# A change to a kernel

A Trainium2 kernel in raw Bass. Each change is traced through the code before it is run; then its result is given, and at the end why.

## The inputs

From the reference program:

~~~python
D_MODEL = 1024
BATCH = 1
SEQ = 256
DEPTH = 2
CHUNK = 64
Q_BLOCK = 128
N_A_LAYERS = DEPTH // 2
N_B_LAYERS = DEPTH - N_A_LAYERS
EPS = 1e-6
NEG = -1e30
A_HEADS = 16
A_HEAD_DIM = D_MODEL // A_HEADS
IDX_HEADS = 8
IDX_DIM = 64
TOPK_MAX = 256
A_IN_COLS = A_HEADS * A_HEAD_DIM + 2 * A_HEAD_DIM + IDX_HEADS * IDX_DIM + IDX_DIM + IDX_HEADS
N_BUCKETS = 32
MAX_DISTANCE = 128
B_HEADS = 16
QK_NOPE = 64
QK_ROPE = 32
QK_DIM = QK_NOPE + QK_ROPE
V_DIM = 64
KV_LORA = 256
Q_LORA = 384
ROPE_THETA = 10000.0
D_FF = 4 * D_MODEL
DEPTH_2 = 1
MLSTM_HEADS = 4
MLSTM_HEAD_DIM = D_MODEL // MLSTM_HEADS
MLSTM_WIDTH = MLSTM_HEADS * MLSTM_HEAD_DIM
MLSTM_CONV = 4
MLSTM_CHUNK = 128
ATTN_GROUPS = ((128, 1), (512, 4), (2048, 16))
ATTN_HEADS_PER_GROUP = 8
ATTN_HEAD_DIM = 64
ATTN_N_GROUPS = len(ATTN_GROUPS)
ATTN_HEADS = ATTN_N_GROUPS * ATTN_HEADS_PER_GROUP
ATTN_WIDTH = ATTN_HEADS * ATTN_HEAD_DIM
ATTN_OUT = ATTN_HEADS_PER_GROUP * ATTN_HEAD_DIM
ATTN_BLOCK = 128
def setup_inputs(seed=0):
    out = dict(first_inputs(seed))
    for name, value in second_inputs(seed + 1).items():
        if name != "x":
            out[name + "_2"] = value
    return out
def setup_inputs(seed=0):
    import zlib
    import numpy as np
    out = dict(_drawn_inputs(seed))
    spreads = {}
    factors = {'a_q_norm': 8.0,
     'a_k_norm': 8.0,
     'kv_norm': 8.0,
     'kv_lora_norm': 8.0,
     'k_norm': 8.0,
     'b_attn_norm': 8.0,
     'b_q_lora_norm': 8.0,
     'b_q_norm': 8.0,
     'norm_mix_g_2': 8.0,
     'conv_b_2': 200.0,
     'mlstm_norm_g_2': 47.006,
     'norm_ffn_g_2': 6.544,
     'rel_bias_2': 2.9,
     'norm_final_g_2': 20.171}
    for name, (base, spread) in spreads.items():
        noise = np.random.default_rng([zlib.crc32(name.encode()), seed]).standard_normal(out[name].shape)
        drawn = base * np.exp(spread * noise) if base else spread * noise
        out[name] = __import__('jax').numpy.asarray(drawn.astype(out[name].dtype))
    for name, factor in factors.items():
        out[name] = (out[name] * factor).astype(out[name].dtype)
    return out
~~~

## The kernel

This version passes the check below. Parts that the changes do not touch are left out, as marked.

~~~python
from contextlib import ExitStack
import math
import numpy as np
import concourse.bass as bass
from concourse import mybir
F32 = mybir.dt.float32
F32R = mybir.dt.float32r
BF16 = mybir.dt.bfloat16
ALU = mybir.AluOpType
ACT = mybir.ActivationFunctionType
AX = mybir.AxisListType.X
P = 128
SEQ = 256
NB = SEQ // P
D = 1024
KT = D // P
# ... lines 17 to 27 left out
D_FF = 4096
STEP = 256
# ... lines 30 to 38 left out
V_LKV, V_LQ, V_ML, V_AQ, V_AK, V_BK, V_BQ, V_CB = 56, 58, 61, 69, 70, 71, 72, 73
V_CW = 89
V_ROWS = V_CW + 64
N_RAW, N_SPLIT = 2, 3
SLOT = 2048
# ... lines 44 to 81 left out
def program(nc, t):
# ... lines 83 to 85 left out
    def sem(name):
        return ctx.enter_context(nc.semaphore(name))
    with ctx:
# ... lines 89 to 91 left out
        wlo = [sb(f"wlo{i}", [P, SLOT], F32R) for i in range(N_SPLIT)]
        hres = sb("hres", [P, NB, D])
# ... lines 94 to 123 left out
        def area(at, *dims, rows=P):
            n = int(np.prod(dims))
            v = arena[0:rows, at:at + n]
# ... lines 127 to 131 left out
        junk = area(2048, NB, D)
# ... lines 133 to 135 left out
        def plan(name, events):
            s = sem(name)
# ... lines 138 to 141 left out
        chunks = []
        def add(name, loads, n, lo="pool", down=None):
            chunks.append({"name": name, "loads": loads, "n": n, "lo": lo, "down": down})
            return len(chunks) - 1
# ... lines 146 to 149 left out
        def cols(name, w, c0, n, k=KT, lo="pool"):
            add(name, [(0, k, n, 0, n, w[:, :, c0:c0 + n])], k * n, lo)
        def rows(name, w, k0, k, n, lo="pool", down=None):
            add(name, [(0, k, n, 0, n, w[:, k0:k0 + k, :])], k * n, lo, down)
# ... lines 154 to 156 left out
        cols("qi0", w_in, A_QI, 256, lo="dve")
        cols("qi1", w_in, A_QI + 256, 256, lo="dve")
# ... lines 159 to 161 left out
                    SLOT, "dve" if j == half == 0 else "pool")
        for j in range(4):
            rows(f"wo{j}", kview(t["a_w_o"][0]), 2 * j, 2, D, lo="dve" if j == 3 else "pool")
        up = [kview(t["mlp_w_up"][i]) for i in range(2)]
        down = [kview(t["mlp_w_down"][i]) for i in range(2)]
        first_of = {}
        def mlp_chunks(i):
            first_of[f"mlp{i}"] = len(chunks)
            n = D_FF // STEP
            seq = [("u", 0)]
            for p in range(n - 1):
                seq += [("u", p + 1), ("d", p)]
            seq.append(("d", n - 1))
# ... lines 175 to 181 stand in the diff
        dkv = kview(t["w_dkv"])
        wdq = kview(t["b_w_dq"][0])
        for half in range(2):
            add(f"dq{'ab'[half]}", [(0, 4, 384, 0, 384, wdq[:, 4 * half:4 * half + 4, :])], 4 * 384, ("dve", "pool")[half])
        for half in range(2):
            add(f"dkv{'ab'[half]}", [(0, 4, 288, 0, 288, dkv[:, 4 * half:4 * half + 4, :])], 4 * 288, ("pool", "dve")[half])
        wuq, wukv = kview(t["b_w_uq"][0]), kview(t["w_ukv"])
        cols("uq0", wuq, 0, 384, k=3)
        cols("ukv0", wukv, 0, 1024, k=2, lo="dve")
        cols("ukv1", wukv, 1024, 1024, k=2)
        for j in range(1, 4):
            cols(f"uq{j}", wuq, 384 * j, 384, k=3)
        for j in range(4):
            rows(f"bo{j}", kview(t["b_w_o"][0]), 2 * j, 2, D)
# ... lines 196 to 204 left out
        for tile in range(8):
# ... lines 206 to 208 left out
            cols(f"{'qm' if tile < 4 else 'km'}{tile % 4}", w_in2, (C_Q if tile < 4 else C_K) + 256 * (tile % 4), 256, lo="dve")
        for name, j in [("qa", 4), ("qa", 5), ("ka", 0)] + [("qa", j) for j in range(4)] + [("ka", j) for j in range(1, 6)]:
            cols(f"{name}{j}", w_in2, (C_QA if name == "qa" else C_KA) + 256 * j, 256, lo="dve")
        for j in range(3):
            for _ in halves_of("va", j, C_VA):
                pass
        for j in range(8):
            cols(f"g{j}", w_in2, C_G + 256 * j, 256, lo="dve")
        for j in range(4):
            cols(f"pa{j}", kview(t["w_proj_a_2"][0]), 256 * j, 256, lo="dve")
        for j in range(2):
            cols(f"pb{j}", kview(t["w_proj_b_2"][0]), 512 * j, 512, k=4, lo="dve")
        for j in range(4):
            rows(f"co{j}", kview(t["w_out_2"][0]), 2 * j, 2, D, lo="dve")
        wg, wu, wd = kview(t["w_gate_2"][0]), kview(t["w_up_2"][0]), kview(t["w_down_2"][0])
        first_of["ffn"] = len(chunks)
        NF = D_FF2 // STEP
        seq = [("g", 0), ("u", 0)]
        for p in range(NF - 1):
            seq += [("g", p + 1), ("u", p + 1), ("d", p)]
        seq.append(("d", NF - 1))
        for x, (kind, j) in enumerate(seq):
            lo = "pool" if x < 2 else "dve"
            if kind == "d":
                rows(f"ffn.d{j}", wd, 2 * j, 2, D, down=(2, j))
            else:
                cols(f"ffn.{kind}{j}", wg if kind == "g" else wu, STEP * j, STEP, lo=lo)
        NC = len(chunks)
        index = {c["name"]: n for n, c in enumerate(chunks)}
        raw_sem = [sem(f"weights_landed{i}") for i in range(N_RAW)] + [sem(f"down_weights_landed{i}") for i in range(2)]
# ... lines 239 to 249 stand in the diff
        n_ring, at_split, turn_of = 0, N_SPLIT - 1, None
        for c in range(NC):
            chunk = chunks[c]
            if chunk["down"]:
                raw_of[c] = N_RAW + chunk["down"][1] % 2
            else:
                raw_of[c] = first_raws[c] if c < len(first_raws) else latent_raws.get(chunk["name"], n_ring % N_RAW)
                n_ring += 1
                high[c] = n_ring
                name = chunk["name"]
                if name == "ffn.g0":
                    turn_of = at_split + 1
                if name.startswith("ffn."):
                    j = int(name[5:])
                    at_split = (turn_of + ((0 if j == 0 else 2) if name[4] == "g" else (j + 1) % 2)) % N_SPLIT
                else:
                    at_split = (at_split + 1) % N_SPLIT
# ... lines 267 to 273 stand in the diff
            count[raw_of[c]] += 16 * len(chunk["loads"])
            landed[c] = count[raw_of[c]]
        chunk_done = {}
        step_sem = sem("chunk_read")
        steps = [0]
        def along(values, i):
            d = values[1] - values[0]
            assert all(b - a == d for a, b in zip(values, values[1:])), values
            return i * d + values[0]
        full_sem = [sem(f"bank{b}_full") for b in range(8)]
        read_sem = [sem(f"bank{b}_read") for b in range(8)]
        uses = [0] * 8
# ... lines 286 to 295 left out
        HI = sem("activation_high_ready")
# ... lines 297 to 309 left out
        s_const = sem("constants_landed")
        s_ident = sem("identity_landed")
        s_first = sem("first_weights_landed")
        plan("first_weights_high_ready", ["A.first"])
        s_vrow_pool = sem("vectors_landed_by_gpsimd")
        s_ones = sem("vector_rows_cleared")
        s_gain = sem("first_gain_landed")
        s_tab_const = sem("table_constants_landed")
        s_x = [sem(f"x_landed{b}") for b in range(NB)]
        s_tab = sem("tables_stored")
        s_skew = sem("bias_rows_shifted")
        s_toep_a = sem("bias_landed_a")
        s_toep = [sem(f"bias_landed{i}") for i in range(2)]
        s_out = sem("output_stored")
        s_fing = sem("final_gain_landed")
        act_step = sem("act_step")
        dve_step = sem("dve_step")
        pool_step = sem("pool_step")
# ... lines 328 to 388 left out
        up_full, half_done = sem("mlp_up_full"), sem("mlp_half_copied")
        sum_done = sem("mlp_halves_summed")
        sq_done, hhi_done, hlo_done = sem("mlp_square_done"), sem("mlp_high_done"), sem("mlp_low_done")
        down_done = sem("mlp_down_done")
        gu_full, silu_done = sem("ffn_gate_up_full"), sem("ffn_silu_done")
        gate_scaled = sem("ffn_gate_scaled")
        down_steps = {2: NF}
        hidden_step = sem("hidden_sums_step")
        hidden_high, hidden_low = sem("hidden_high_ready"), sem("hidden_low_ready")
        down_sum = sem("down_weight_sums_step")
        down_high_raw, down_high_sum = sem("down_weight_high_ready"), sem("down_sum_high_ready")
        down_low_raw, down_low_sum = sem("down_weight_low_ready"), sem("down_sum_low_ready")
        seven_done = sem("down_seven_read")
# ... lines 402 to 409 left out
        NM = D_FF // STEP
# ... lines 411 to 416 left out
        lrow_a, lrow_c = area(14608, 512, rows=16), area(19472, 512, rows=24)
        one_hot_a, one_hot_c = area(15632, 512, rows=32), area(18448, 512, rows=32)
        off_c = area(18960, 512, rows=24)
        casts = area(19984, 2, P)
        relb = area(20240, 64, rows=32)
# ... lines 422 to 427 left out
        C = {"qa": area(0, 12, SEQ), "ka": area(3072, 12, SEQ), "qk": area(6144, 16, SEQ),
# ... lines 429 to 431 left out
             "gT": area(16392, 2, SEQ, rows=M_HEADS), "g": area(16904, 4, SEQ, rows=M_HEADS),
# ... lines 433 to 437 left out
        neg_row = area(16904 + 2 * SEQ, SEQ + P, rows=M_HEADS)
        ones4 = area(18184, SEQ, rows=M_HEADS)
# ... lines 440 to 442 left out
        raw_bufs = [raw[0][:, :], raw[1][:, :], down_raw[:, 0:SLOT], area(16384, SLOT),
# ... lines 444 to 450 left out
        fin_g = area(19456, D)
        fin = area(10240, NB, D)
# ... lines 453 to 507 left out
        def _(pe):
# ... lines 509 to 516 left out
            def weights(c):
                pe.wait_ge(lo_sem[chunks[c]["lo"]], low[c])
            def slot(c, k, n):
                v = [w[split_of[c]][:, 0:k * n].rearrange("p (k n) -> p k n", n=n) for w in (whi, wlo)]
# ... lines 521 to 525 left out
            def feature_major(name, x, b, n=256, kt=KT, ready=None, between=None):
# ... lines 527 to 529 left out
                for nt in range(n // P):
# ... lines 531 to 542 left out
                    elif between:
# ... lines 544 to 558 left out
            def down_products(c, xh, xl, start, stop, closing, skip=False, banks=(0, 1, 2, 3), quarters=(0, 1, 2, 3)):
                hi, lo = slot(c, 2, D)
# ... lines 561 to 654 left out
            def seven_products(s, p, order, loop=None, start=False, closing=None, part=None):
                def count(at):
                    return along([at(x) for x in loop[0]], loop[1]) if loop else at(p)
# ... lines 658 to 670 left out
            def four_products(s, n):
# ... lines 672 to 674 left out
                wh, wl = [w[p % 2][:, 0:2 * D].rearrange("p (k n) -> p k n", n=D) for w in (down_hi, down_lo)]
# ... lines 676 to 684 left out
            def mlp(i):
                n, tag = f"M{i}", ("wo", "bo")[i]
                c0, b0 = first_of[f"mlp{i}"], i * NM
# ... lines 688 to 690 left out
                def up_step(c, s_count, lo_count, j2, tiles=None):
                    pe.wait_ge(lo_sem[chunks[c]["lo"]], lo_count)
                    if s_count is not None:
                        pe.wait_ge(sum_done, s_count)
                    hi, lo = slot(c, KT, STEP)
# ... lines 696 to 701 left out
                def down_step(c, h_count, lo_count, j3, start, last):
                    pe.wait_ge(lo_sem[chunks[c]["lo"]], lo_count)
# ... lines 704 to 712 left out
                up_step(c0, None, low[c0], 0, first_tiles(n, tag))
                for b in range(4):
                    open_bank(names[b], b)
                chunk_done[c0] = (up_full, b0 + 1)
                for p in range(NM - 1):
                    cu, cd = turn(p)
                    chunk_done[cu] = (up_full, b0 + p + 2)
                    chunk_done[cd] = (down_done, i * (NM - 1) + p + 1)
                chunk_done[c0 + 2 * NM - 1] = full[names[3]]
                for p in range(3):
                    cu, cd = turn(p)
                    up_step(cu, b0 + p if p else None, low[cu], (p + 1) % 2)
                    down_step(cd, b0 + p + 1, low[cd], p % 3, p == 0, False)
                with pe.Fori(0, 2) as r:
                    for q in range(6):
                        ps_ = [3 + 6 * y + q for y in range(2)]
                        cu, cd = turn(ps_[0])
                        up_step(cu, along([b0 + p for p in ps_], r),
                                along([low[turn(p)[0]] for p in ps_], r), q % 2)
                        down_step(cd, along([b0 + p + 1 for p in ps_], r),
                                  along([low[turn(p)[1]] for p in ps_], r), q % 3, False, False)
                c = c0 + 2 * NM - 1
                down_step(c, b0 + NM, low[c], (NM - 1) % 3, False, True)
# ... lines 736 to 790 left out
            for _ in range(8):
# ... lines 792 to 813 left out
            for part in range(2):
                if part:
                    pe.wait_ge(hi_sem, high[c])
# ... lines 817 to 926 left out
            mlp(0)
# ... lines 928 to 1061 left out
            mlp(1)
# ... lines 1063 to 1121 left out
            out = open_bank("C.cols", 3)
# ... lines 1123 to 1126 left out
            close_bank(ins, "C.cols")
# ... lines 1128 to 1245 left out
            def wide_step(name, b, lo_count, free, tiles=None):
                c = index[f"ffn.{name}"]
                pe.wait_ge(lo_sem[chunks[c]["lo"]], lo_count)
                if free is not None:
                    pe.wait_ge(*free)
                hi, lo = slot(c, KT, STEP)
# ... lines 1252 to 1259 left out
            wide_step("g0", 4, low[c0], None, first_tiles("F", "co"))
            wide_step("u0", 6, low[c0 + 1], None)
# ... lines 1262 to 1266 left out
            wide_step("g1", 5, low[index["ffn.g1"]], None)
            wide_step("u1", 7, low[index["ffn.u1"]], None)
# ... lines 1269 to 1275 left out
            def ffn_turn(p, loop=None, closing=None, cut_at=3):
                def count(at):
                    return along([at(x) for x in loop[0]], loop[1]) if loop else at(p)
                wide_step(f"g{p + 1}", 0, count(lambda x: low[index[f"ffn.g{x + 1}"]]), (hidden_step, count(free_up)))
                seven_products(2, p, SEVEN[:cut_at], loop, False, closing, 0)
                wide_step(f"u{p + 1}", 0, count(lambda x: low[index[f"ffn.u{x + 1}"]]),
# ... lines 1282 to 1284 left out
            with pe.Fori(0, 3) as r:
                for q in range(2):
                    ps_ = [2 + 2 * y + q for y in range(3)]
                    ffn_turn(ps_[0], (ps_, r))
            ffn_turn(8)
            ffn_turn(9, None, "F", 2)
            four_products(2, "F")
        @block.sync
        def _(sp):
            for b in range(NB):
                sp.dma_start(hres[:, b, :], t["x"][0, b * P:b * P + P, :]).then_inc(s_x[b], 16)
            def load(c):
                for off, k, n, col, w, src in chunks[c]["loads"]:
                    dst = raw_bufs[raw_of[c]][:, off:off + k * n].rearrange("p (k n) -> p k n", n=n)
                    sp.dma_start(dst[:, :, col:col + w], src).then_inc(raw_sem[raw_of[c]], 16)
            def freed(cs, r=None):
# ... lines 1301 to 1306 stand in the diff
            started = set()
            def static(c):
                if c in started:
                    return
                started.add(c)
                if chunks[c]["down"] == (2, 0):
                    sp.wait_ge(*full["pb1.1"])
                if chunks[c]["down"] == (2, 1):
                    sp.wait_ge(*done["C.m3.lo"])
                if prev_raw[c] is not None:
                    freed([c])
                load(c)
            def ring(cs, view, row0, is_down, r):
# ... lines 1320 to 1323 left out
                dst = raw_bufs[raw_of[c]]
                if is_down:
                    src = view[:, bass.ds(r * (2 * dj) + 2 * j0, 2), :]
                    dst = dst.rearrange("p (k n) -> p k n", n=D)
                else:
                    src = view[:, :, bass.ds(r * (STEP * dj) + STEP * j0, STEP)]
                    dst = dst.rearrange("p (k n) -> p k n", n=STEP)
                sp.dma_start(dst, src).then_inc(raw_sem[raw_of[c]], 16)
# ... lines 1332 to 1339 left out
            while c < NC:
                name = chunks[c]["name"]
                if name in ("mlp0.u0", "mlp1.u0"):
# ... lines 1343 to 1345 left out
                    with sp.Fori(0, 4) as r:
                        for q in range(3):
                            for w in range(2):
                                turns = [c + 7 + 6 * y + 2 * q + w for y in range(4)]
                                js = [3 + 3 * y + q + (1 - w) for y in range(4)]
                                ring(turns, down[i] if w else up[i], js, w == 1, r)
                    static(c + 31)
                    c += 32
                elif name == "ffn.g0":
# ... lines 1355 to 1363 left out
                    static(NC - 1)
                    c = NC
# ... lines 1366 to 1384 left out
        def _(pool):
# ... lines 1386 to 1433 left out
            for c in range(NC):
                if chunks[c]["name"] in ("wo0", "wo1"):
                    scale_queries(int(chunks[c]["name"][2]))
                if chunks[c]["name"] == "dqb":
                    turn_tables()
                if chunks[c]["name"] == "ukv1":
                    rotate_key()
                if chunks[c]["name"] == "uq1":
                    square_queries(0)
                if chunks[c]["name"] == "uq2":
                    scale_key_rope(0)
                if chunks[c]["name"] == "bo0":
# ... lines 1446 to 1451 stand in the diff
                pool.wait_ge(hi_sem, high[c])
                step = n // 4 if chunks[c]["name"][0:2] in ("dk", "uq", "uk", "bo") else n
                for at in range(0, n, step):
                    ins = T(wlo[split_of[c]][:, at:at + step], raw_bufs[raw_of[c]][:, at:at + step],
                            f(whi[split_of[c]][:, at:at + step]), ALU.subtract)
                ins.then_inc(lo_sem["pool"], 1)
            pool.wait_ge(s_fing, 16)
            for b, half in ((0, 0), (0, 1), (1, 0)):
                pool.wait_ge(*read[f"F.res{2 * b + half}"])
                v = slice(512 * half, 512 * half + 512)
                run(T(fin[:, b, v], hres[:, b, v], fin_g[:, v], ALU.mult), done[f"Z.g{b}{half}"])
        @block.scalar
        def _(act):
            n_act = [0]
            def run(out, in_, func, then=None, **kw):
                ins = nc.scalar.activation(out, in_, func, **kw)
                if then is None:
                    n_act[0] += 1
                    then = (act_step, n_act[0])
                ins.then_inc(then[0], 1)
                act.wait_ge(*then)
            next_split = [0]
            def split_one(c, landed_value, done_pair):
                act.wait_ge(raw_sem[raw_of[c]], landed_value)
                if done_pair is not None:
# ... lines 1477 to 1482 stand in the diff
                def count(at):
                    return along([at(x) for x in loop[0]], loop[1]) if loop else at(p)
                c = down_chunk(s, p)
                if p == down_steps[s] - 1:
                    act.wait_ge(raw_sem[raw_of[c]], landed[c])
                    act.wait_ge(seven_done, sums_count(s, p - 2))
                    nc.scalar.activation(down_hi[p % 2][:, 0:SLOT], raw_bufs[raw_of[c]], ACT.Copy).then_inc(down_high_raw, 1)
                    return
                if "raw" in parts:
                    act.wait_ge(raw_sem[raw_of[c]], count(lambda x: landed[down_chunk(s, x)]))
                    if p >= 2:
                        act.wait_ge(seven_done, count(lambda x: sums_count(s, x - 2)))
                    nc.scalar.activation(down_hi[p % 2][:, 0:1536], raw_bufs[raw_of[c]][:, 512:SLOT],
                                         ACT.Copy).then_inc(down_high_raw, 1)
                if "sum" in parts:
                    act.wait_ge(down_sum, count(lambda x: 3 * sums_count(s, x)))
                    nc.scalar.activation(down_hi[p % 2][:, 1536:3584], wsum.rearrange("p a n -> p (a n)"),
                                         ACT.Copy).then_inc(down_high_sum, 1)
            def hidden_copy(s, p, loop=None):
                def count(at):
                    return along([at(x) for x in loop[0]], loop[1]) if loop else at(p)
# ... lines 1504 to 1508 left out
                nc.scalar.activation(hidden_hi[p % 2][:, v], hidden[:, v], ACT.Copy).then_inc(hidden_high, 1)
            def first_copy(n):
                act.wait_ge(*full[f"{n}.M1"])
                nc.scalar.activation(wsum[:, 0, :], psum[:, 4, :], ACT.Copy).then_inc(read[f"{n}.M1"][0], 1)
            def split_to(name_or_index):
                last = index[name_or_index] if isinstance(name_or_index, str) else name_or_index
                while next_split[0] <= min(last, NC - 1):
                    c = next_split[0]
                    if not chunks[c]["down"]:
# ... lines 1518 to 1521 left out
            def evac(name, out, func=ACT.Copy, **kw):
# ... lines 1523 to 1531 left out
            def final_norm():
                run(spare, ident[:, 0:1], ACT.Sqrt)
                for b in range(NB):
# ... lines 1535 to 1539 left out
                    run(sd[:, b:b + 1], ss4[:, 2 * b:2 * b + 1], ACT.Sqrt, done[f"Z.sd{b}"],
                        bias=ms[:, b:b + 1], scale=1.0 / D)
                act.wait_ge(*done["Z.rs1"])
                run(fin[:, 1, 512:D], fin[:, 1, 512:D], ACT.Copy, done["Z.out11"], scale=rs[:, 1:2])
                act.dma_start(t["out"][0, P:SEQ, 512:D], fin[:, 1, 512:D]).then_inc(s_out, 16)
            def late_norm(n, tag, behind_high=None):
                for k in range(KT):
# ... lines 1547 to 1551 left out
                    nc.scalar.activation(xA[:, 0, k, :], psum[:, late_bank[n][2 * (k // 4) + k % 2], at:at + 256],
                                         ACT.Copy, scale=vec(gain_of[n][0] + k)).then_inc(done[f"{n}.hi{k}"][0], 1)
# ... lines 1554 to 1559 left out
            def high(name, out, src_name):
                act.wait_ge(*full[src_name])
                run(out, bank_view(src_name, out), ACT.Copy, done[name])
            def mlp(i):
                n = f"M{i}"
                c0, b0 = first_of[f"mlp{i}"], i * NM
                split_to(c0 + 1)
                late_norm(n, ("wo", "bo")[i])
                def step(u_count, sq_count, j2, j3, splits):
                    act.wait_ge(up_full, u_count)
                    nc.scalar.activation(half_buf[:, j2, :].rearrange("p (a b) -> p a b", b=SEQ),
                                         psum[:, 4 + 2 * j2:6 + 2 * j2, SEQ:512], ACT.Copy).then_inc(half_done, 1)
                    if splits:
                        split_one(*splits[0])
                    act.wait_ge(sq_done, sq_count)
                    nc.scalar.activation(xC[:, 1024 * j3:1024 * j3 + 512], sqr_buf, ACT.Copy).then_inc(hhi_done, 1)
                    if splits:
                        split_one(*splits[1])
                def static(p):
                    a = c0 + 1 + 2 * p
                    step(b0 + p + 1, b0 + p + 1, p % 2, p % 3,
                         [(c, landed[c], chunk_done[prev_split[c]]) for c in (a + 1, a + 2)] if p < NM - 1 else None)
                for p in range(3):
                    static(p)
                with act.Fori(0, 2) as r:
                    for q in range(6):
                        ps_ = [3 + 6 * y + q for y in range(2)]
                        splits = []
                        for w in (1, 2):
                            cs = [c0 + 1 + 2 * p + w for p in ps_]
                            assert len({chunk_done[prev_split[c]][0] for c in cs}) == 1
                            splits.append((cs[0], along([landed[c] for c in cs], r),
                                           (chunk_done[prev_split[cs[0]]][0],
                                            along([chunk_done[prev_split[c]][1] for c in cs], r))))
                        step(along([b0 + p + 1 for p in ps_], r), along([b0 + p + 1 for p in ps_], r), (q + 1) % 2, q % 3, splits)
                next_split[0] = c0 + 2 * NM
                static(NM - 1)
# ... lines 1597 to 1606 left out
            for k in range(KT):
# ... lines 1608 to 1611 left out
                nc.scalar.activation(xA[:, 0, k, :], psum[:, k % 4, (k // 4) * 256:(k // 4) * 256 + 256], ACT.Copy,
                                     scale=gain_a[:, k:k + 1]).then_inc(done[f"A.hi{k}"][0], 1)
                if k == 3:
                    act.wait_ge(s_first, 32)
                    run(whi[0][:, 0:800], raw[0][:, 0:800], ACT.Copy, done["A.first"])
            act.wait_ge(raw_sem[0], landed[0])
            nc.scalar.activation(whi[0][:, 800:1600], raw[0][:, 800:1600], ACT.Copy).then_inc(hi_sem, 1)
# ... lines 1619 to 1633 left out
            def evac_a(name, out, **kw):
                act.wait_ge(*full[name])
                run(out, bank_view(name, out), ACT.Copy, read[name], **kw)
            def index_relu(h):
                act.wait_ge(*full[f"A.dots{h}"])
                v = psum[:, bank[f"A.dots{h}"], 0:384]
                run(v, v, ACT.Relu, done[f"A.relu{h}"], scale=A_DIM ** -0.5 * IDX_HEADS ** -0.5)
# ... lines 1641 to 1643 left out
            run(vecs[:, :], psum[:, bank["vecs"], 0:V_ROWS], ACT.Copy, read["vecs"])
# ... lines 1645 to 1657 left out
            def query_half(j):
                for blk in range(NB):
                    v = A["q"][:, blk, 512 * j:512 * j + 512]
                    evac_a(f"q{j}.{blk}", v, scale=rs[:, blk:blk + 1])
# ... lines 1662 to 1666 left out
            def query_turned(*tiles):
                for i in tiles:
                    evac_a(f"A.qT{i}", A["qT"][:, 2 * i:2 * i + 2, :], scale=vec(V_AQ))
# ... lines 1670 to 1672 left out
            evac_a("A.kT", A["kT"], scale=vec(V_AK))
# ... lines 1674 to 1679 left out
            def out_high(L, g):
                act.wait_ge(*full[f"{L}.oT{g}"])
                v = xA[:, 0, 2 * g:2 * g + 2, :]
                run(v, bank_view(f"{L}.oT{g}", v), ACT.Copy, done[f"{L}.oT{g}.hi"])
            def heads(L, tag, between, behind=0):
                split_at = {"A": {6: 1, 10: 2}, "B": {2: 0, 5: 1, 9: 2}}[L]
                for h in range(16):
# ... lines 1687 to 1690 left out
                    for blk, c0, w in ((0, 0, 128), (1, 128, 256)):
                        at, c = (h // 4) * 8 + blk * 4 + h % 4, (h % 4) * 2 + blk
                        if L == "A":
                            run(A["P"][:, h % 4, c0:c0 + w], A["P"][:, h % 4, c0:c0 + w], ACT.Exp,
                                done[f"A.h{h}.exp"] if blk else None, bias=mx[:, c:c + 1], scale=-1.0,
                                accum_out=den[:, at:at + 1])
                        else:
                            run(B["P"][:, h % 4, c0:c0 + w], psum[:, bank[f"B.h{h}.S"], c0:c0 + w], ACT.Exp,
                                read[f"B.h{h}.S"] if blk else None, bias=nmx[:, c:c + 1],
                                scale=hr[:, blk * 16 + h:blk * 16 + h + 1], accum_out=den[:, at:at + 1])
# ... lines 1701 to 1705 left out
            def between_a(h):
                if h == 2:
                    query_turned(2)
                if h == 4:
                    act.wait_ge(*full["tab_c"])
                    run(lrow_c, psum[0:24, bank["tab_c"], :], ACT.Copy, read["tab_c"])
# ... lines 1712 to 1716 left out
            mlp(0)
# ... lines 1718 to 1720 left out
            for g, (x, v) in enumerate(((xB, V_B), (xA, V_KV))):
                for k in range(KT):
                    if k % 4 >= 2:
                        act.wait_ge(*done[f"B.{'qk'[g]}lo{k - 2}"])
                    elif g:
# ... lines 1726 to 1729 left out
                    nc.scalar.activation(x[:, 0, k, :], psum[:, late_bank["B"][2 * (k // 4) + k % 2], at:at + 256],
                                         ACT.Copy, scale=vec(v + k)).then_inc(done[f"B.{'qk'[g]}hi{k}"][0], 1)
# ... lines 1732 to 1735 left out
            def latent_high(nt):
                act.wait_ge(*full[f"B.z{nt}"])
                run(cqT[:, 0, nt, :], psum[:, bank[f"B.z{nt}"], 0:SEQ], ACT.Copy, done[f"B.z{nt}.hi"], scale=vec(V_LQ + nt))
# ... lines 1739 to 1745 left out
            def copy_queries(j, blk):
# ... lines 1747 to 1751 left out
                run(q[:, :, 0:QK_DIM], src, ACT.Copy)
                run(q[:, :, QK_DIM:P], src[:, :, NOPE:QK_DIM], ACT.Copy, read[f"uq{j}.{blk}"])
            def keys_values(g, i):
# ... lines 1755 to 1757 left out
                run(B["v"][:, blk, 512 * g + 256 * (i % 2):512 * g + 256 * (i % 2) + 256].rearrange("p (h d) -> p h d", d=V_DIM),
                    src[:, :, NOPE:P], ACT.Copy, scale=cks[:, blk:blk + 1])
# ... lines 1760 to 1769 left out
            def keys_turned(u):
                act.wait_ge(*full[f"B.kT{u}"])
                run(B["kT"][:, 2 * u:2 * u + 2, :], bank_view(f"B.kT{u}", B["kT"][:, 0:2, :]), ACT.Copy, read[f"B.kT{u}"],
                    scale=vec(V_BK))
# ... lines 1774 to 1780 left out
            for blk in range(NB):
                act.wait_ge(*full[f"B.dkv{blk}"])
                run(B["ckv"][:, blk, :], psum[:, bank[f"B.dkv{blk}"], 0:288], ACT.Copy, done[f"B.ckv{blk}"])
            input_square(1)
            for k in range(2):
                act.wait_ge(*full[f"B.cT{k}"])
                run(ckvT[:, 0, k, :], psum[:, bank[f"B.cT{k}"], 0:SEQ], ACT.Copy, done[f"B.cT{k}.hi"], scale=vec(V_LKV + k))
# ... lines 1788 to 1822 left out
            mlp(1)
# ... lines 1824 to 1831 left out
            run(row_scale, psum[:, bank["C.rs"], 0:SEQ], ACT.Copy, read["C.rs"])
# ... lines 1833 to 1837 left out
            def token_copy(name, blocks=range(NB)):
                j = int(name[-1])
                for blk in blocks:
# ... lines 1841 to 1844 left out
                    run(out, bank_view(f"{name}.{blk}", out), ACT.Copy, read[f"{name}.{blk}"], scale=late_scale[:, blk:blk + 1])
            token_copy("vm0")
            split_to("qm1")
            for c in range(8):
# ... lines 1849 to 1859 left out
                if c == 6:
                    act.wait_ge(*read["if.0"])
                    run(C["g"][:, 0, :], C["gT"][:, 1, :], ACT.Abs)
                    run(C["g"][:, 0, :], C["g"][:, 0, :], ACT.Exp, done["C.exp"], scale=-1.0)
# ... lines 1864 to 1874 left out
            def mlstm_tail(h):
                act.wait_ge(*done[f"C.rec{h}"])
                for blk in range(NB):
                    run(C["hm"][:, blk, h * 256:h * 256 + 256], psum[:, bank[f"C.n{h}{blk}"], 0:256], ACT.Copy,
                        read[f"C.n{h}{blk}"], scale=mrec[:, blk * 4 + h:blk * 4 + h + 1],
# ... lines 1880 to 1885 left out
            act.wait_ge(*read["C.cols"])
# ... lines 1887 to 1894 left out
            for k in range(KT):
                if k % 2 == 0:
                    act.wait_ge(*full[f"C.hT{k // 2}"])
                run(xB[:, 0, k, :], psum[:, bank[f"C.hT{k // 2}"], (k % 2) * 256:(k % 2) * 256 + 256], ACT.Copy,
                    done[f"C.ya{k // 2}.hi"] if k % 2 else None, scale=vec(V_ML + k))
# ... lines 1900 to 1910 left out
            def turned_copy(h):
                act.wait_ge(*full[f"C.h{h}.T2"])
                run(C["PT1"][:, h % 2, :], psum[:, bank[f"C.h{h}.T2"], 0:384], ACT.Copy, read[f"C.h{h}.T2"])
            def out_high_c(i):
                act.wait_ge(*read[f"C.y{i}"])
                run(xC[:, 256 * i:256 * i + 256], C["y"], ACT.Copy, done[f"C.ybT{i}.hi"])
# ... lines 1917 to 1950 left out
            for k in range(4):
                act.wait_ge(*done[f"C.m{k}"])
                run(xA[:, 0, 2 * k:2 * k + 2, :].rearrange("p a b -> p (a b)"), C["m"][:, k % 2, :], ACT.Copy,
# ... lines 1954 to 1966 left out
            run(rs_row, psum[:, bank["F.rs"], 0:SEQ], ACT.Copy, read["F.rs"])
            def count(at, p, loop):
                return along([at(x) for x in loop[0]], loop[1]) if loop else at(p)
# ... lines 1970 to 1974 left out
            def split_loop(cs, r):
                pairs = [chunk_done[prev_split[c]] for c in cs]
                split_one(cs[0], along([landed[c] for c in cs], r), (pairs[0][0], along([v for _, v in pairs], r)))
            def ffn_step(p, loop=None):
# ... lines 1979 to 1981 left out
                for w in "gu":
                    if loop:
                        split_loop([index[f"ffn.{w}{x + 2}"] for x in loop[0]], loop[1])
                    elif p < NF - 2:
# ... lines 1986 to 1994 left out
            with act.Fori(0, 3) as r:
                for q in range(2):
                    ps_ = [2 + 2 * y + q for y in range(3)]
                    ffn_step(ps_[0], (ps_, r))
# ... lines 1999 to 2004 left out
        def _(dve):
# ... lines 2006 to 2015 left out
            def low_part(c, hi_value=None):
                dve.wait_ge(hi_sem, high[c] if hi_value is None else hi_value)
                n = chunks[c]["n"]
                V.tensor_tensor(wlo[split_of[c]][:, 0:n], raw_bufs[raw_of[c]][:, 0:n], f(whi[split_of[c]][:, 0:n]),
                                ALU.subtract).then_inc(lo_sem["dve"], 1)
            def low_of(name):
                low_part(index[name])
            def low_loop(cs, r):
                low_part(cs[0], along([high[c] for c in cs], r))
            def hidden_sums(s, p, loop=None):
                def step(k, ins):
                    ins.then_inc(hidden_step, 1)
                    at = [hidden_count(s, x, k) for x in (loop[0] if loop else (p,))]
                    dve.wait_ge(hidden_step, along(at, loop[1]) if loop else at[0])
                x = hidden.rearrange("p (a n) -> p a n", n=P)
                step(2, V.tensor_tensor(x[:, 6, :], x[:, 0, :], x[:, 1, :], ALU.subtract))
                step(3, V.tensor_tensor(x[:, 4:6, :], x[:, 0::6, :], x[:, 2:3, :].to_broadcast([P, 2, P]), ALU.subtract))
                V.tensor_tensor(x[:, 7, :], x[:, 3, :], x[:, 5, :], ALU.add).then_inc(hidden_step, 1)
            def weight_sums(s, p, loop=None):
                def step(k, ins):
                    ins.then_inc(down_sum, 1)
                    at = [3 * sums_count(s, x) - 3 + k for x in (loop[0] if loop else (p,))]
                    dve.wait_ge(down_sum, along(at, loop[1]) if loop else at[0])
                c = down_chunk(s, p)
                at = [landed[down_chunk(s, x)] for x in (loop[0] if loop else (p,))]
                dve.wait_ge(raw_sem[raw_of[c]], along(at, loop[1]) if loop else at[0])
                b = raw_bufs[raw_of[c]].rearrange("p (a n) -> p a n", n=512)
                step(1, V.tensor_tensor(wsum[:, 0:2, :], b[:, 0:1, :].to_broadcast([P, 2, 512]), b[:, 1:3, :], ALU.add))
                step(2, V.tensor_tensor(wsum[:, 2, :], b[:, 1, :], wsum[:, 1, :], ALU.add))
                V.tensor_tensor(wsum[:, 3, :], b[:, 3, :], wsum[:, 2, :], ALU.add).then_inc(down_sum, 1)
            def sum_low(s, p, loop=None):
                at = [sums_count(s, x) for x in (loop[0] if loop else (p,))]
                dve.wait_ge(down_high_sum, along(at, loop[1]) if loop else at[0])
                V.tensor_tensor(down_lo[p % 2][:, 1536:3584], wsum.rearrange("p a n -> p (a n)"),
                                f(down_hi[p % 2][:, 1536:3584]), ALU.subtract).then_inc(down_low_sum, 1)
            def raw_low(s, p, loop=None):
                at = [whole_count(s, x) for x in (loop[0] if loop else (p,))]
                dve.wait_ge(down_high_raw, along(at, loop[1]) if loop else at[0])
                a, n = (0, SLOT) if p == down_steps[s] - 1 else (512, 1536)
                V.tensor_tensor(down_lo[p % 2][:, 0:n], raw_bufs[N_RAW + p % 2][:, a:a + n], f(down_hi[p % 2][:, 0:n]),
                                ALU.subtract).then_inc(down_low_raw, 1)
            def hidden_rest(s, p, loop=None):
                at = [whole_count(s, x) for x in (loop[0] if loop else (p,))]
                dve.wait_ge(hidden_high, along(at, loop[1]) if loop else at[0])
# ... lines 2060 to 2062 left out
            def seven_sums(n):
                def scaled(b, half, src, scale, then=None):
                    h = hres[:, b, 512 * half:512 * half + 512]
                    run(V.scalar_tensor_tensor(h, src, scale[:, b:b + 1], h, ALU.mult, ALU.add), then)
# ... lines 2067 to 2089 left out
            def mean_square(n, b):
                dve.wait_ge(*done[f"{n}.ss{b}"])
                run(V.tensor_tensor(ms[:, b:b + 1], ss4[:, 2 * b:2 * b + 1], ss4[:, 2 * b + 1:2 * b + 2], ALU.add))
                run(V.tensor_scalar(ms[:, b:b + 1], ms[:, b:b + 1], 1.0 / D, EPS, ALU.mult, ALU.add),
                    done[f"{n}.ms{b}"] if n in ("C", "F") else None)
            def late_norm(n, tag, behind_low=None):
# ... lines 2096 to 2106 left out
                if behind_low is not None:
                    low_part(behind_low)
# ... lines 2109 to 2122 left out
            def final_norm():
                def mean(b):
                    dve.wait_ge(*done[f"Z.ss{b}"])
                    run(V.tensor_scalar(ms[:, b:b + 1], ss4[:, 2 * b + 1:2 * b + 2], 1.0 / D, EPS, ALU.mult, ALU.add),
# ... lines 2127 to 2142 left out
                run(V.tensor_tensor(fin[:, 1, 512:D], hres[:, 1, 512:D], fin_g[:, 512:D], ALU.mult))
# ... lines 2144 to 2150 left out
            def mlp(i, before_it):
                n = f"M{i}"
                late_norm(n, before_it)
                c0, b0 = first_of[f"mlp{i}"], i * NM
                def step(r_count, h_count, before, j2, j3, splits):
                    dve.wait_ge(half_done, r_count)
                    if before is not None:
                        dve.wait_ge(hlo_done, before)
                    V.tensor_tensor(sum_buf.rearrange("p (a b) -> p a b", b=SEQ), psum[:, 4 + 2 * j2:6 + 2 * j2, 0:SEQ],
                                    half_buf[:, j2, :].rearrange("p (a b) -> p a b", b=SEQ), ALU.add).then_inc(sum_done, 1)
                    dve.wait_ge(sum_done, r_count)
                    V.scalar_tensor_tensor(sqr_buf, sum_buf, 0.0, sum_buf, ALU.max, ALU.mult).then_inc(sq_done, 1)
                    if splits:
                        low_part(*splits[0])
# ... lines 2165 to 2183 stand in the diff
            dve.wait_ge(*full["gain_a"])
            run(V.tensor_copy(gain_a, bk("gain_a", 0, KT)), read["gain_a"])
            for k in range(KT):
                dve.wait_ge(*done[f"A.hi{k}"])
                ins = V.scalar_tensor_tensor(xA[:, 1, k, :], psum[:, k % 4, (k // 4) * 256:(k // 4) * 256 + 256],
                                             gain_a[:, k:k + 1], f(xA[:, 0, k, :]), ALU.mult, ALU.subtract)
                ins.then_inc((done[f"A.lo{k}"] if k < 4 else read[f"A.xT{k - 4}"])[0], 1)
            low_of("kvwi")
            low_of("qi0")
            dve.wait_ge(*full["tab_a"])
            run(V.tensor_scalar(lrow_a, bk("tab_a", 0, 512, 16), -1.0, None, ALU.mult), read["tab_a"])
# ... lines 2195 to 2197 left out
            run(V.tensor_scalar(ms, ms, 1.0 / D, EPS, ALU.mult, ALU.add), done["A.ms"])
# ... lines 2199 to 2294 left out
            def min_a(h):
                dve.wait_ge(*full[f"A.h{h}.S"])
                for blk, c0, w in ((0, 0, 128), (1, 128, 256)):
                    at = (h % 4) * 2 + blk
                    run(V.tensor_tensor_reduce(out=A["P"][:, h % 4, c0:c0 + w], in0=bk(f"A.h{h}.S", c0, c0 + w),
                                               in1=A["toep"][:, h, 256 - w:256], scale=1.0, scalar=3e38,
# ... lines 2301 to 2319 left out
            mlp(0, "wo")
# ... lines 2321 to 2343 left out
            for blk in range(NB):
                dve.wait_ge(*done[f"B.ckv{blk}"])
                for c0, c1, sums in ((0, KV_LORA, csum), (KV_LORA, 288, krs)):
                    src = bk(f"B.dkv{blk}", c0, c1)
                    run(V.tensor_tensor_reduce(out=B["lsq"][:, c0:c1], in0=src, in1=B["ckv"][:, blk, c0:c1], scale=1.0, scalar=0.0, op0=ALU.mult,
# ... lines 2349 to 2356 left out
            run(V.tensor_scalar(ms, ms, 1.0 / D, EPS, ALU.mult, ALU.add))
# ... lines 2358 to 2444 left out
            mlp(1, "bo")
# ... lines 2446 to 2450 left out
            def low_to(c):
                while next_low[0] <= min(c, index["co3"]):
                    low_part(next_low[0])
# ... lines 2454 to 2516 left out
            dve.wait_ge(*full["C.cols"])
            run(V.tensor_copy(st[:, 216:232], bk("C.cols", 0, 16)), read["C.cols"])
# ... lines 2519 to 2565 left out
            def logit_max(h):
# ... lines 2567 to 2570 left out
                run(V.tensor_tensor_reduce(out=p[:, 0:384].rearrange("p (g s) -> p g s", s=128),
                                           in0=bk(f"C.h{h}.S0", 0, 384).rearrange("p (g s) -> p g s", s=128),
                                           in1=toep.rearrange("p (g s) -> p g s", s=SEQ)[:, :, 128:256], scale=1.0,
                                           scalar=-3e38, op0=ALU.add, op1=ALU.max, accum_out=mxs[:, 0:1]), read[f"C.h{h}.S0"])
                run(V.tensor_scalar(nmx[:, at:at + 1], mxs[:, 0:1], -1.0, None, ALU.mult), done[f"C.h{h}.max0"])
                for n, (c0, w) in ((1, (0, 512)), (2, (512, 256))):
                    dve.wait_ge(*full[f"C.h{h}.S{n}"])
                    run(V.tensor_tensor_reduce(out=p[:, 384 + c0:384 + c0 + w], in0=bk(f"C.h{h}.S{n}", 0, w),
                                               in1=toep[:, c0:c0 + w], scale=1.0, scalar=-3e38, op0=ALU.add,
# ... lines 2580 to 2648 left out
            low_part(c0 + 3)
            dve.wait_ge(*read["F.rs"])
            def count(at, p, loop):
                return along([at(x) for x in loop[0]], loop[1]) if loop else at(p)
# ... lines 2653 to 2667 left out
            def ffn_step(p, loop=None, begun=False):
# ... lines 2669 to 2678 left out
                for w in "gu":
                    if loop:
                        low_loop([index[f"ffn.{w}{x + 2}"] for x in loop[0]], loop[1])
                    elif p < NF - 2:
                        low_part(index[f"ffn.{w}{p + 2}"])
# ... lines 2684 to 2691 left out
            low_part(index["ffn.g2"])
            product(1)
            hidden_sums(2, 1)
            low_part(index["ffn.u2"])
            ffn_step(1, None, True)
            with dve.Fori(0, 3) as r:
                for q in range(2):
                    ps_ = [2 + 2 * y + q for y in range(3)]
                    ffn_step(ps_[0], (ps_, r))
# ... lines 2701 to 2711 left out
def kernel(**inputs):
# ... lines 2713 to 2721 left out
    tensors["out"] = nc.dram_tensor("out_0", (1, SEQ, D), F32, kind="ExternalOutput").ap()
# ... lines 2723 to 2725 left out
~~~

## The check

Each version is built for the chip and then run in the instruction-level simulator with its race detector on. The run must end, and the outputs must be finite and agree with the reference within bounds. A version can fail by a data race, a semaphore race, a deadlock, NaN or inf, wrong values, a read of memory that it has not written, or a refusal by the build. The simulator fills memory that was never written with NaN and refuses most reads of bytes that still belong to an earlier tile.

## Change 1, to the kernel above

~~~diff
--- before.py
+++ after.py
@@ -175,7 +175,7 @@
             for x, (kind, j) in enumerate(seq):
                 lo = "pool" if x < 2 else "dve"
                 if kind == "u":
-                    cols(f"mlp{i}.u{j}", up[i], STEP * j, STEP, lo=lo)
+                    cols(f"mlp{i}.u{j}", up[i], STEP * j, STEP, lo="pool" if j < 2 else "dma")
                 else:
                     rows(f"mlp{i}.d{j}", down[i], 2 * j, 2, D, lo=lo)
         mlp_chunks(0)
@@ -239,11 +239,13 @@
         raw_sem += [sem(f"first_weights_landed{i}") for i in range(3)]
         raw_sem += [sem(f"latent_weights_landed{i}") for i in range(3)]
         hi_sem = sem("weight_high_ready")
-        lo_sem = {"pool": sem("weight_low_ready_pool"), "dve": sem("weight_low_ready_dve")}
+        lo_sem = {"pool": sem("weight_low_ready_pool"), "dve": sem("weight_low_ready_dve"),
+                  "dma": sem("weight_low_ready_dma")}
+        negated = sem("weight_high_negated")
         landed, count = [0] * NC, [0] * (N_RAW + 8)
         latent_raws = {"ukv0": 7, "ukv1": 8, "uq1": 9}
         first_raws = (0, 1, 4, 5, 6, 0, 1, 4, 5, 6, 4)
-        low, low_n = [0] * NC, {"pool": 0, "dve": 0}
+        low, low_n = [0] * NC, {"pool": 0, "dve": 0, "dma": 0}
         high, raw_of, split_of = [0] * NC, [0] * NC, [None] * NC
         prev_raw, prev_split = [None] * NC, [None] * NC
         last_raw, last_split = {}, {}
@@ -267,7 +269,7 @@
                 split_of[c] = at_split
                 prev_split[c] = last_split.get(at_split)
                 last_split[at_split] = c
-                low_n[chunk["lo"]] += 1
+                low_n[chunk["lo"]] += 16 if chunk["lo"] == "dma" else 1
                 low[c] = low_n[chunk["lo"]]
             prev_raw[c] = last_raw.get(raw_of[c])
             last_raw[raw_of[c]] = c
@@ -1301,6 +1303,8 @@
                 users = [prev_raw[c] for c in cs]
                 if chunks[users[0]]["down"]:
                     semaphore, values = down_low_raw, [whole_count(*chunks[x]["down"]) for x in users]
+                elif chunks[users[0]]["lo"] == "dma":
+                    semaphore, values = negated, [low[x] // 16 for x in users]
                 else:
                     semaphore, values = lo_sem[chunks[users[0]]["lo"]], [low[x] for x in users]
                 sp.wait_ge(semaphore, values[0] if r is None else along(values, r))
@@ -1446,6 +1450,14 @@
                     scale_key_rope(1)
                     square_queries(1)
                     square_queries(2)
+                if chunks[c]["lo"] == "dma":
+                    pool.wait_ge(negated, low[c] // 16)
+                    if low[c] > 16:
+                        pool.wait_ge(lo_sem["dma"], low[c] - 16)
+                    (_, k, n, _, _, src), = chunks[c]["loads"]
+                    pool.dma_start(wlo[split_of[c]][:, 0:k * n].rearrange("p (k n) -> p k n", n=n), src,
+                                   accum_op=ALU.add).then_inc(lo_sem["dma"], 16)
+                    continue
                 if chunks[c]["down"] or chunks[c]["lo"] != "pool":
                     continue
                 n = chunks[c]["n"]
@@ -1477,6 +1489,9 @@
                     act.wait_ge(*done_pair)
                 n = chunks[c]["n"]
                 nc.scalar.activation(whi[split_of[c]][:, 0:n], raw_bufs[raw_of[c]][:, 0:n], ACT.Copy).then_inc(hi_sem, 1)
+                if chunks[c]["lo"] == "dma":
+                    nc.scalar.activation(wlo[split_of[c]][:, 0:n], raw_bufs[raw_of[c]][:, 0:n], ACT.Copy,
+                                         scale=-1.0).then_inc(negated, 1)
             def split_static(c):
                 split_one(c, landed[c], None if prev_split[c] is None else chunk_done[prev_split[c]])
             def down_high(s, p, loop=None, parts=("raw", "sum")):
@@ -2165,19 +2180,16 @@
                     dve.wait_ge(hhi_done, h_count)
                     V.tensor_tensor(xC[:, 1024 * j3 + 512:1024 * j3 + 1024], sqr_buf,
                                     f(xC[:, 1024 * j3:1024 * j3 + 512]), ALU.subtract).then_inc(hlo_done, 1)
-                    if splits:
-                        low_part(*splits[1])
                 def static(p):
                     a = c0 + 1 + 2 * p
-                    step(b0 + p + 1, b0 + p + 1, b0 + p if b0 + p else None, p % 2, p % 3, [(c, high[c]) for c in (a + 1, a + 2)] if p < NM - 1 else None)
+                    step(b0 + p + 1, b0 + p + 1, b0 + p if b0 + p else None, p % 2, p % 3, [(a + 1, high[a + 1])] if p < NM - 1 else None)
                 for p in range(3):
                     static(p)
                 with dve.Fori(0, 2) as r:
                     for q in range(6):
                         ps_ = [3 + 6 * y + q for y in range(2)]
                         v = along([b0 + p + 1 for p in ps_], r)
-                        step(v, v, along([b0 + p for p in ps_], r), (q + 1) % 2, q % 3, [(c0 + 1 + 2 * ps_[0] + w, along([high[c0 + 1 + 2 * p + w] for p in ps_], r))
-                                       for w in (1, 2)])
+                        step(v, v, along([b0 + p for p in ps_], r), (q + 1) % 2, q % 3, [(c0 + 2 + 2 * ps_[0], along([high[c0 + 2 + 2 * p] for p in ps_], r))])
                 static(NM - 1)
             run(V.memset(vrows, 1.0), (s_ones, 1))
             run(V.memset(ones_sq[:, :], 1.0), done["ones"])
~~~

### Trace

1. The diff, hunk by hunk.
 - Up chunks `mlp{i}.u{j}` with j >= 2 take lo "dma"; u0 and u1 stay "pool". Down chunks keep `lo=lo`.
 - New semaphores `lo_sem["dma"]` and `negated`, and a new count in `low_n`.
 - `low_n` steps by 16 for a dma chunk.
 - `freed` on the sync queue waits on `negated` when the previous user of the raw buffer is a dma chunk.
 - The gpsimd loop issues an accumulating DMA from DRAM into `wlo[split_of[c]]`, then `continue`.
 - `split_one` on the scalar engine adds a second activation, raw times -1 into `wlo`, incrementing `negated`.
 - The vector `mlp` step drops `low_part(*splits[1])`, and its split lists shrink to one chunk per turn.

2. Chunk layout of one MLP. NM = 4096 / 256 = 16. `seq` is u0, then (u1, d0), (u2, d1), ... (u15, d14), then d15. Position 0 is u0, position 1+2p is u(p+1), position 2+2p is d(p) for p = 0..14, and position 31 is d15. So odd positions hold up chunks, except 31. Lo kinds: 0 and 1 pool; 3, 5, ... 29 dma (14 chunks); 2, 4, ... 30 and 31 dve (16 chunks).

3. The arithmetic of the new low part. `wlo` is F32R, so the activation stores minus the rounded weight, and adding the source gives weight minus high. Is the DMA legal on its queue? The Trainium skill's DMA page ties accumulation and casting to GpSimd-issued transfers, and says a float32r destination always casts; `pool.dma_start` is that queue. Whether both may be combined in one transfer the Trainium skill does not say; no printed line refuses it. The unpacking `(_, k, n, _, _, src), =` matches the six-field tuple from `cols`, with k = 8, n = 256, 2048 elements, exactly SLOT.

4. Order of the DMA against its neighbours. For u2 of the first MLP, low = 16: `pool.wait_ge(negated, 1)`, then the DMA. For u3, low = 32: `negated >= 2` and `lo_sem["dma"] >= 16`, so no two DMAs share an increment in flight. The tensor engine waits `lo_sem["dma"]` at 16, 32, ... 224 for u2..u15. The slot's earlier reader is covered by `act.wait_ge(*done_pair)` ahead of both activations. This closes for the up chunks.

5. Raw buffers. The ring has two buffers, so position x follows x-2. u3 at position 5 follows u2: `negated >= 1`. In the sync loop, w = 0 gives positions 7+6y+2q, whose users are 5..27, all dma; w = 1 gives even positions, whose users are dve. `static(c + 31)` loads d15 after u15, waiting `negated >= 14`, which u15's own negation supplies. The high copy precedes the negation on the scalar queue, which the skill's PSUM page calls strict FIFO. No hole here in the first MLP.

6. Vector engine, turn by turn. Formerly turn p served positions 2+2p and 3+2p. Now `static(p)` passes `[(a + 1, high[a + 1])]` with a = c0+1+2p, that is position 2+2p. Turn 0: d0 at 2. Turn 1: d1 at 4. In the loop, `c0 + 2 + 2 * ps_[0]` with ps_ = [3+q, 9+q]: q = 0 serves 8 and 20; q = 5 serves ps_ = [8, 14], positions 18 and 30. `static(NM - 1)` has `None` for splits, since p < 15 fails.

7. Does position 31 still get its low part? In the removed form turn 14, w = 2, served 3+28 = 31, which is d15, a dve chunk. The removed call was thus not only for up chunks. The gpsimd loop skips d15, because its lo is neither "dma" nor "pool": `if chunks[c]["down"] or chunks[c]["lo"] != "pool": continue`. Nothing else printed serves it inside `mlp`.

8. What waits for it. With B the dve count before the first MLP, low[d0] = B+1, low[d14] = B+15, low[d15] = B+16. The vector engine makes 15 increments in `mlp`, reaching B+15. The tensor engine ends with `down_step(c, b0 + NM, low[c], ...)`, whose first line is `pe.wait_ge(lo_sem[chunks[c]["lo"]], lo_count)` with B+16. It is not met by anything in `mlp`.

9. Could a later chunk supply the missing increment? The next dve chunk is dqa. Its high copy could go ahead: its slot's previous chunk is position 29, gated by `up_full`, and its raw follows d14. Whether the vector engine reaches dqa's low part before waiting for the MLP's result banks lies in left-out lines. If it waits first, tensor and vector stop on each other at once. If not, the tensor engine passes with d15's low slot unfinished, but every later dve wait is still one increment short: dqa needs B+17, and so on. The second MLP omits its own d15, making two missing. The last dve chunk's tensor wait then asks for a value never reached. Either branch ends in a hang, unless something else is reported first.

10. Scalar loop, same turn. For q = 5, w = 2, cs = [c0+19, c0+31] = u10 and d15. `split_one(cs[0], ...)` tests u10's lo, so the extra activation is in the loop body for both trips. On trip 1 it writes minus the high part of d15 into that slot's `wlo` and makes `negated` 15 where only 14 dma chunks exist. The two chunks share slot and raw buffer (distance 12), so the builder's `along` and the one-semaphore assert (both `down_done`: positions 16 and 28) hold.

11. Effect of that excess. In the second MLP u2 has low = 240, so gpsimd waits `negated >= 15`, already true from the first MLP; the accumulate would be unordered with the negation. That would be a data race, but gpsimd walks chunks in order and must first pass the high waits of every chunk between, which the stalled tensor work holds back through slot reuse.

12. Weighing. The fault met first is the missing low part of `mlp0.d15`: 15 increments against a wait for 16, with no dependence on schedule. The early accumulate of the second MLP lies behind it, as do the wrong low values of the branch in step 9. The forecast is a deadlock, with the tensor engine waiting on the vector low semaphore at the end of the first MLP or at a dve chunk soon after.

Verdict before the run: it deadlocks (chance of passing: 3 in 100).

### Result

The version deadlocked.

~~~text
DeadlockException: Deadlock detected!
simulate(): machine quiescent with 25 timeline(s) still parked — deadlock:
  core 0 I-1519: parked on SemWait { wait: SyncWait { sync_type: semaphore, id: 112, ant_name: Some("weight_low_ready_dve"), wait_mode: sem_ge_imm, wait_value: Some(22), wait_reg: None }, receive_overhead_ns: 12 }
  core 0 I-6690: parked on SemWait { wait: SyncWait { sync_type: semaphore, id: 112, ant_name: Some("weight_low_ready_dve"), wait_mode: sem_ge_imm, wait_value: Some(22), wait_reg: None }, receive_overhead_ns: 0 }
  core 0 I-7088: parked on SemWait { wait: SyncWait { sync_type: semaphore, id: 110, ant_name: Some("weight_high_ready"), wait_mode: sem_ge_imm, wait_value: Some(46), wait_reg: None }, receive_overhead_ns: 35 }
  core 0 I-7683: parked on SemWait { wait: SyncWait { sync_type: semaphore, id: 101, ant_name: Some("weights_landed1"), wait_mode: sem_ge_imm, wait_value: Some(320), wait_reg: None }, receive_overhead_ns: 4 }
[cut]
~~~

## Trying a fix

Steps 7 to 10 found it. The first, second and fourth printed lines fit step 9's second branch: probably tensor and sync wait for `dqa`'s dve count, 22, and scalar for `dkva`'s raw (320). The cut hides the rest. Giving d15 lo "dma" cures the missing low and step 10's stray negation together.

~~~diff
--- before.py
+++ after.py
@@ -178,5 +178,5 @@
                     cols(f"mlp{i}.u{j}", up[i], STEP * j, STEP, lo="pool" if j < 2 else "dma")
                 else:
-                    rows(f"mlp{i}.d{j}", down[i], 2 * j, 2, D, lo=lo)
+                    rows(f"mlp{i}.d{j}", down[i], 2 * j, 2, D, lo="dma" if j == n - 1 else lo)
         mlp_chunks(0)
         dkv = kview(t["w_dkv"])
~~~

Each MLP then has 15 dma chunks, 15 negations and 15 dve lows, matching all three loops. `down_step` waits 240 for the first d15, `freed` waits `negated` at 15, and u2 of the second MLP needs 16, so its accumulate follows its own negation. The source unpacks with k = 2, n = 1024. The remaining risk is a race or a wrong value that the hang hid, or a left-out line tied to d15's old kind. Chance of passing: 80 in 100.

The patched version passed the check.

The run confirms that the passing check needs no other line; the patched version was not run on a chip. The patch cures the fault and completes the change: d15's low part moves to the accumulate too. Vector work gains no new order; d15's low part now stands behind u15's accumulate. "The cut hides the rest" is wrong for the third line, which is printed and waits for `weight_high_ready` 46. Which engines are parked remains a guess at left-out lines.

## Why change 1 failed

The rule, from the code: each chunk with lo "dve" owes one increment of `lo_sem["dve"]`, and `split_one` owes one negation to each dma chunk and to no other. The removed `low_part(*splits[1])` met the first in turn 14, for d15; before the change no negation existed.

Five dve chunks appear to precede the first MLP (kvwi, qi0, qi1, one query half, wo3; some of those lines are left out). Then `low[d15]` is 21, and the vector engine reaches 20 at the end of the MLP. Its low part for dqa makes 21, which meets d15's waits falsely, and nothing makes the next count.

By the code's arithmetic a chip would hang too. Before that, d15's products may read a low slot that holds only the negated high part.

The trace in hindsight. The forecast of a deadlock was right. Steps 7 and 8 decided it, and both hold.

One clause of step 11 is too broad: gpsimd does not pass the high waits of every chunk between, since `continue` skips the dve chunks without a wait; it makes that wait only for the pool chunks. The conclusion that the second MLP's early accumulate lies behind the hang stands, since the wait for 46 fits the pool chunk dkva.

Step 9 left two branches open because of left-out lines. With five dve chunks ahead of the MLP, the message points to the second. The stop then comes as early as dqa, well before the "last dve chunk". On that count gpsimd had passed the high wait for dqb, so dqb's load had already passed its wait for d15's low part.

The second fault, steps 10 and 11 (`negated` reaching 15 for 14 dma chunks), is absent from the patched version: d15 is then the fifteenth dma chunk, and the second MLP's u2 waits for 16. No run reached the race itself.

To carry over. When a call in a loop is dropped because its chunks moved to another path, list what that call served in every turn, the last included, and recount the semaphore's increments against every chunk still assigned to it.
